# A change to a kernel

A Trainium2 kernel in raw Bass. Each change is traced through the code before it is run; then its result is given, and at the end why.

## The inputs

From the reference program:

~~~python
D_MODEL = 1024
BATCH = 1
SEQ = 256
DEPTH = 2
ATT_HEADS = 8
ATT_HEAD_DIM = 64
ATT_WIDTH = ATT_HEADS * ATT_HEAD_DIM
MLSTM_HEADS = 4
MLSTM_HEAD_DIM = 128
MLSTM_WIDTH = MLSTM_HEADS * MLSTM_HEAD_DIM
CONV_WIDTH = 4
GMLP_GROUPS = 4
GMLP_GROUP_DIM = 128
GMLP_WIDTH = GMLP_GROUPS * GMLP_GROUP_DIM
CHUNK = 128
D_FF = 2816
FFN_RES = 0.5
N_BRANCH = 3
EPS = 1e-6
SPLITS = (3 * ATT_WIDTH, ATT_HEADS,
          2 * MLSTM_WIDTH, MLSTM_WIDTH, MLSTM_HEADS, MLSTM_HEADS, MLSTM_WIDTH,
          2 * GMLP_WIDTH, N_BRANCH * D_MODEL)
D_IN = 3 * ATT_WIDTH + ATT_HEADS + 3 * MLSTM_WIDTH + 2 * MLSTM_HEADS + MLSTM_WIDTH + 2 * GMLP_WIDTH + N_BRANCH * D_MODEL
kernel_name = 'hybrid_fox_mlstm_gmlp_macaron'
_drawn_inputs = setup_inputs
def setup_inputs(seed: int = 0) -> dict:
    key = jax.random.key(seed)
    ks = jax.random.split(key, 25)
    f32 = jnp.float32
    def nrm(k, shape, scale):
        return jax.random.normal(k, shape, f32) * scale
    def gain(k, shape):
        return 1.0 + 0.02 * jax.random.normal(k, shape, f32)
    out_scale = (2 * DEPTH) ** -0.5
    return {
        'x': nrm(ks[0], (BATCH, SEQ, D_MODEL), 1.0),
        'norm_ffn1': gain(ks[1], (DEPTH, D_MODEL)),
        'ffn1_gate': nrm(ks[2], (DEPTH, D_MODEL, D_FF), D_MODEL ** -0.5),
        'ffn1_up': nrm(ks[3], (DEPTH, D_MODEL, D_FF), D_MODEL ** -0.5),
        'ffn1_down': nrm(ks[4], (DEPTH, D_FF, D_MODEL), D_FF ** -0.5 * out_scale),
        'norm_mix': gain(ks[5], (DEPTH, D_MODEL)),
        'w_in': nrm(ks[6], (DEPTH, D_MODEL, D_IN), D_MODEL ** -0.5),
        'b_f_att': jnp.linspace(1.0, 5.0, ATT_HEADS, dtype=f32)[None, :] + nrm(ks[7], (DEPTH, ATT_HEADS), 0.1),
        'b_i_ml': nrm(ks[8], (DEPTH, MLSTM_HEADS), 0.1),
        'b_f_ml': jnp.linspace(3.0, 6.0, MLSTM_HEADS, dtype=f32)[None, :] + nrm(ks[9], (DEPTH, MLSTM_HEADS), 0.1),
        'conv_ml': nrm(ks[10], (DEPTH, CONV_WIDTH, 2 * MLSTM_WIDTH), CONV_WIDTH ** -0.5),
        'norm_ml_head': gain(ks[11], (DEPTH, MLSTM_WIDTH)),
        'norm_gmlp': gain(ks[12], (DEPTH, GMLP_WIDTH)),
        'w_spatial': nrm(ks[13], (DEPTH, GMLP_GROUPS, CHUNK, CHUNK), CHUNK ** -0.5),
        'b_spatial': 1.0 + nrm(ks[14], (DEPTH, GMLP_GROUPS, CHUNK), 0.1),
        'w_br_att': nrm(ks[15], (DEPTH, ATT_WIDTH, D_MODEL), ATT_WIDTH ** -0.5),
        'w_br_ml': nrm(ks[16], (DEPTH, MLSTM_WIDTH, D_MODEL), MLSTM_WIDTH ** -0.5),
        'w_br_gmlp': nrm(ks[17], (DEPTH, GMLP_WIDTH, D_MODEL), GMLP_WIDTH ** -0.5),
        'w_out': nrm(ks[18], (DEPTH, D_MODEL, D_MODEL), D_MODEL ** -0.5 * out_scale),
        'norm_ffn2': gain(ks[19], (DEPTH, D_MODEL)),
        'ffn2_gate': nrm(ks[20], (DEPTH, D_MODEL, D_FF), D_MODEL ** -0.5),
        'ffn2_up': nrm(ks[21], (DEPTH, D_MODEL, D_FF), D_MODEL ** -0.5),
        'ffn2_down': nrm(ks[22], (DEPTH, D_FF, D_MODEL), D_FF ** -0.5 * out_scale),
        'norm_final': gain(ks[23], (D_MODEL,)),
    }
def setup_inputs(seed=0):
    import zlib
    import numpy as np
    out = dict(_drawn_inputs(seed))
    spreads = {}
    factors = {'norm_ffn1': 8.0,
     'norm_mix': 4.808,
     'b_i_ml': 64.0,
     'norm_ml_head': 64.0,
     'norm_gmlp': 27.357,
     'norm_ffn2': 8.0,
     'norm_final': 8.4,
     'b_spatial': 3.741}
    for name, (base, spread) in spreads.items():
        noise = np.random.default_rng([zlib.crc32(name.encode()), seed]).standard_normal(out[name].shape)
        drawn = base * np.exp(spread * noise) if base else spread * noise
        out[name] = __import__('jax').numpy.asarray(drawn.astype(out[name].dtype))
    for name, factor in factors.items():
        out[name] = (out[name] * factor).astype(out[name].dtype)
    return out
~~~

## The kernel

This version passes the check below. Parts that the changes do not touch are left out, as marked.

~~~python
from contextlib import ExitStack
import concourse.bass as bass
from concourse import mybir
F32 = mybir.dt.float32
F32R = mybir.dt.float32r
BF16 = mybir.dt.bfloat16
ALU = mybir.AluOpType
ACT = mybir.ActivationFunctionType
AX = mybir.AxisListType
P = 128
EPS = 1e-6
NEG = -1e30
RING = 3
LOAD_INC = 96
class Chain:
    def __init__(self, engine, sem, layer, per_layer):
        self.engine, self.sem, self.n, self.per_layer = engine, sem, 0, per_layer
        self.base = layer * per_layer
    def __call__(self, instruction):
        instruction.then_inc(self.sem, 1)
        self.n += 1
        self.engine.wait_ge(self.sem, self.base + self.n)
    def end(self):
        assert self.n == self.per_layer, (self.n, self.per_layer)
def trunk(nc, x, norm_ffn1, ffn1_gate, ffn1_up, ffn1_down, norm_mix, w_in, b_f_att, b_i_ml, b_f_ml,
# ... lines 26 to 28 left out
    S = x.shape[1]
    NT = S // P
    KD = D // P
    AH = b_f_att.shape[1]
    MH = b_i_ml.shape[1]
    AW, MW = w_br_att.shape[1], w_br_ml.shape[1]
    DH = AW // AH
    NTAP = conv_ml.shape[1]
    CB = 512
    WB = 256
    NB = DFF // WB
    NGATE = 3 * D // CB
    MF, MI, AF = 0, 32, 64
    SMALL = AF + AH
    GROUP = 3 * CB + AH
    assert NT == 2 and KD == 8 and AW == MW == CB and AH == 2 * MH and DH == 64 and GROUP == 3 * CB + 2 * MH
    FFN_UNITS = 3 * NB
    U_SMALL = FFN_UNITS
    U_WI = U_SMALL + 2
    U_GATE = U_WI + 18
    U_BR = U_GATE + 2 * NGATE
    U_OUT = U_BR + 6
# ... lines 51 to 53 left out
    ATT_SCALE = DH ** -0.5
    ML_SCALE = float(P) ** -0.5
    TURN_BANKS, MERGED_BANKS = (4, 6), (2, 4)
    PROWS = 2 * MH + NTAP * KD
    with ExitStack() as ctx:
        def sb(name, shape, dt=F32):
            return ctx.enter_context(nc.sbuf_tensor(name, shape, dt))
        def sem(name):
            return ctx.enter_context(nc.semaphore(name))
        ps = ctx.enter_context(nc.psum_tensor("ps", [P, 8, 512], F32))
        xs = sb("xs", [P, NT, D])
        xT_hi = sb("xT_hi", [P, KD, S], F32R)
        xT_lo = sb("xT_lo", [P, KD, S], F32R)
# ... lines 67 to 69 left out
        featT = sb("featT", [P, 6, 4, S])
        tokv = sb("tokv", [P, 3, NT, CB])
        gates = sb("gates", [P, NGATE, NT, CB])
# ... lines 73 to 76 left out
        z_rows = sb("z_rows", [P, S])
# ... lines 78 to 85 left out
        wsT = sb("wsT", [P, 4, P])
        lcol = sb("lcol", [P, PROWS])
        lb = sb("lb", [P, 1])
        ident = sb("ident", [P, P])
        ident16 = sb("ident16", [P, P], BF16)
# ... lines 91 to 97 stand in the diff
        h = gates[:, 0, 1, :].rearrange("p (t n) -> p t n", t=NT)
        hT_hi = [yT_hi[:, 0, i:i + 2, :] for i in (0, 2)]
        hT_lo = [yT_lo[:, 0, i:i + 2, :] for i in (0, 2)]
        xhat = scr[:, 0:2 * D].rearrange("p (t n) -> p t n", t=NT)
# ... lines 102 to 110 left out
        w_intra = scr[:, 1024:2048].rearrange("p (c n) -> p c n", c=2)
# ... lines 112 to 119 left out
        prow = gates[0:PROWS, 2, 0, 0:P]
        squared = gates[:, 3:5].rearrange("p b t n -> p b (t n)")
        ssq, rstd = tiny[:, 0:2], tiny[:, 2:4]
# ... lines 123 to 125 left out
        negmax, rsum = tiny[:, 16:24], tiny[:, 24:32]
        rinv = tiny[:, 32:40]
        n_state = tiny[:, 40:44]
        w_inter = tiny[:, 44:48]
        den, rden = tiny[:, 48:56], tiny[:, 56:64]
# ... lines 131 to 137 stand in the diff
        const_ready, masks_ready = sem("const_ready"), sem("masks_ready")
        par_turned, lcol_ready, wsT_copied, wsT_ready = sem("par_turned"), sem("lcol_ready"), sem("wsT_copied"), sem("wsT_ready")
        hi_ready = sem("hi_ready")
        lo_ready = sem("lo_ready")
        unit_done = sem("unit_done")
        x_ready, ssq_ready, rstd_ready, xhat_ready = sem("x_ready"), sem("ssq_ready"), sem("rstd_ready"), sem("xhat_ready")
        ones_ready = sem("ones_ready")
        xT_turned, xT_hi_ready, xT_lo_ready = sem("xT_turned"), sem("xT_hi_ready"), sem("xT_lo_ready")
# ... lines 146 to 152 stand in the diff
        gelu_v_done, gelu_u_done, gssq_ready, grstd_ready, vhat_ready = (
            sem("gelu_v_done"), sem("gelu_u_done"), sem("gssq_ready"), sem("grstd_ready"), sem("vhat_ready"))
        z_ready, expz_ready, exp1_ready, lnz_ready, ls_ready = (
            sem("z_ready"), sem("expz_ready"), sem("exp1_ready"), sem("lnz_ready"), sem("ls_ready"))
        spatial_done, gm_gained, gm_y_ready, gm_hi_ready, gm_lo_ready = (
            sem("spatial_done"), sem("gm_gained"), sem("gm_y_ready"), sem("gm_hi_ready"), sem("gm_lo_ready"))
        rows_ready, rexp_ready, conv_ready, mlqk_ready = sem("rows_ready"), sem("rexp_ready"), sem("conv_ready"), sem("mlqk_ready")
        decay_done, rT_done, w_intra_ready, rT_ready = sem("decay_done"), sem("rT_done"), sem("w_intra_ready"), sem("rT_ready")
        kq_done, k_turned, k_tok_ready, qk_ready, v_w_ready = (
            sem("kq_done"), sem("k_turned"), sem("k_tok_ready"), sem("qk_ready"), sem("v_w_ready"))
        state_done, intra_done, c_state_ready, n_state_ready = sem("state_done"), sem("intra_done"), sem("c_state_ready"), sem("n_state_ready")
        inter_done, h_num_ready, hsq_ready, hssq_ready, hrstd_ready, hn_ready = (
            sem("inter_done"), sem("h_num_ready"), sem("hsq_ready"), sem("hssq_ready"), sem("hrstd_ready"), sem("hn_ready"))
        ml_turned, so_ready, ml_y_ready, ml_hi_ready, ml_lo_ready = (
            sem("ml_turned"), sem("so_ready"), sem("ml_y_ready"), sem("ml_hi_ready"), sem("ml_lo_ready"))
# ... lines 168 to 174 stand in the diff
            def at(ap, layer):
                return ap[bass.ds(layer, 1)]
            def load(layer, j, slot, parts, turn=0):
                sp.wait_ge(lo_ready, UNITS * layer + j + RING * turn + 1)
                for dst, src in parts:
                    sp.dma_start(dst, src).then_inc(raw_loaded[slot], LOAD_INC // len(parts))
            def gate_up(layer, j, slot, wg, wu, half, t, turn=0):
                dst = w_raw[:, slot, :].rearrange("p (k n) -> p k n", k=4)
# ... lines 183 to 185 left out
            def down(layer, j, slot, wd, t, turn=0):
                dst = w_raw[:, slot, :].rearrange("p (k n) -> p k n", k=2)
# ... lines 188 to 202 left out
            def w_in_block(layer, j, slot, col, half, turn=0):
                dst = w_raw[:, slot, :].rearrange("p (k n) -> p k n", k=4)
                src = at(w_in, layer).rearrange("o (k p) n -> p (o k) n", p=P)[:, 4 * half:4 * half + 4, bass.ds(col, CB)]
                load(layer, j, slot, [(dst[:, k:k + 2, :], src[:, k:k + 2, :]) for k in (0, 2)], turn)
            def rows256(layer, j, slot, w, r):
                dst = w_raw[:, slot, :].rearrange("p (k n) -> p k n", k=2)
# ... lines 209 to 212 left out
            with sp.Fori(0, DEPTH, 1) as l:
# ... lines 214 to 230 left out
                for half in range(2):
                    j = U_SMALL + half
                    dst = w_raw[:, j % RING, 0:4 * SMALL].rearrange("p (k n) -> p k n", k=4)
# ... lines 234 to 318 left out
        def _(act):
            def split(layer, j, turn=0, width=2048):
                slot = j % RING
                act.wait_ge(raw_loaded[slot], LOAD_INC * (UNITS // RING * layer + j // RING + turn + 1))
                act.wait_ge(unit_done, UNITS * layer + j + RING * turn + 1)
                nc.scalar.copy(w_hi[:, slot, 0:width], w_raw[:, slot, 0:width]).then_inc(hi_ready, 1)
            def pe_has(layer, j, turn=0):
                act.wait_ge(unit_done, UNITS * layer + j + RING * turn + RING + 1)
            def turn_in(group, banks=TURN_BANKS, parts=range(4)):
                for i in parts:
                    t, q = i // 2, i % 2
                    act.wait_ge(xT_turned, 4 * group + i + 1)
                    src = ps[:, banks[t] + q, :].rearrange("p (c n) -> p c n", c=4)
                    nc.scalar.copy(xT_hi[:, 4 * q:4 * q + 4, t * P:(t + 1) * P], src).then_inc(xT_hi_ready, 1)
# ... lines 333 to 337 left out
            def silus(layer, call, b, t):
                act.wait_ge(gu0_done, NB * call + t + 1)
                nc.scalar.activation(silu[:, 0, :], ps[:, 4, 0:WB], ACT.Silu, scale=rstd[:, 0:1]).then_inc(silu_done, 1)
            def silu1():
                nc.scalar.activation(silu[:, 1, :], ps[:, 5, 0:WB], ACT.Silu, scale=rstd[:, 1:2]).then_inc(silu_done, 1)
            def hT(call, t, last=0):
                act.wait_ge(hT_turned, NB * call + t + 1)
                nc.scalar.copy(hT_hi[last], ps[:, 6 + last, :].rearrange("p (k n) -> p k n", k=2)).then_inc(hT_hi_ready, 1)
            def ffn(l, call, b, n, next_width=2048):
                split(l, b + RING)
                act.wait_ge(rstd_ready, 2 * n + 2)
# ... lines 349 to 358 left out
                with act.Fori(1, NB - 1, 1) as t:
                    block(t)
                    split(l, b + 3, t)
                    split(l, b + 4, t)
                block(NB - 1)
# ... lines 364 to 392 stand in the diff
                        if b == 4:
                            act.wait_ge(ml_lo_ready, l + 1)
                        act.wait_ge(gate0_done, NGATE * l + b + 1)
# ... lines 396 to 418 stand in the diff
                    order(nc.scalar.activation(rows, z_rows[0:SMALL, :], ACT.Abs))
                    nc.scalar.activation(rows, rows, ACT.Exp, scale=-1.0).then_inc(expz_ready, 1)
                    act.wait_ge(exp1_ready, l + 1)
                    nc.scalar.activation(rows, rows, ACT.Ln).then_inc(lnz_ready, 1)
                def row_exp():
                    act.wait_ge(rows_ready, l + 1)
                    nc.scalar.activation(r_row[0:MH, :], r_row[0:MH, :], ACT.Exp).then_inc(rexp_ready, 1)
                def ml_silu():
# ... lines 427 to 433 stand in the diff
                    act.wait_ge(decay_done, l + 1)
                    nc.scalar.activation(w_intra, ps[:, 6:8, :], ACT.Exp).then_inc(w_intra_ready, 1)
                def ml_k_tok():
                    act.wait_ge(k_turned, l + 1)
                    nc.scalar.copy(k_tok, ps[:, 1, :]).then_inc(k_tok_ready, 1)
                def ml_state():
                    act.wait_ge(state_done, l + 1)
                    nc.scalar.copy(c_state, ps[:, 1, :]).then_inc(c_state_ready, 1)
                def ml_squares():
                    act.wait_ge(h_num_ready, l + 1)
                    nc.scalar.activation(ml_y, scr[:, 2560:3584], ACT.Square).then_inc(hsq_ready, 1)
                def ml_hi():
                    act.wait_ge(ml_y_ready, l + 1)
                    nc.scalar.copy(yT_hi[:, 1].rearrange("p c t -> p (c t)"), ml_y).then_inc(ml_hi_ready, 1)
                def gm_hi():
                    act.wait_ge(gm_y_ready, l + 1)
                    nc.scalar.copy(yT_hi[:, 2].rearrange("p c t -> p (c t)"), gm_y).then_inc(gm_hi_ready, 1)
                def att_exp(p):
                    act.wait_ge(max_ready, 4 * l + p + 1)
                    for e in range(2):
                        for t in range(2):
                            src = ps[:, 2 + e, 0:256] if t else ps[:, 2 + e, 256:384]
                            dst = prob[:, 512 * e:512 * e + 256] if t else prob[:, 512 * e + 256:512 * e + 384]
                            c = 4 * (p % 2) + 2 * e + t
                            nc.scalar.activation(dst, src, ACT.Exp, bias=negmax[:, c:c + 1],
                                                 accum_out=rsum[:, c:c + 1]).then_inc(prob_ready, 1)
                def att_probT(p):
                    act.wait_ge(p_turned, 4 * l + p + 1)
                    dst = probT.rearrange("p (e n) -> p e n", e=2)[:, :, 0:384]
                    nc.scalar.copy(dst, ps[:, 2:4, 0:384]).then_inc(probT_ready, 1)
                def att_yT():
# ... lines 465 to 480 stand in the diff
                split(l, U_FFN2 - 1 + RING)
                ffn(l, 2 * l + 1, U_FFN2, 3 * l + 2)
                order.end()
            squares(3 * DEPTH)
        @block.vector
        def _(dve):
            dve.sem_inc(lo_ready, RING)
            def split(layer, j, turn=0, width=2048):
                slot = j % RING
                dve.wait_ge(hi_ready, UNITS * layer + j + RING * turn + 1)
                nc.vector.tensor_tensor(w_lo[:, slot, 0:width], w_raw[:, slot, 0:width],
                                        w_hi[:, slot, 0:width].bitcast(F32), ALU.subtract).then_inc(lo_ready, 1)
            def pe_has(layer, j, turn=0):
                dve.wait_ge(unit_done, UNITS * layer + j + RING * turn + RING + 1)
# ... lines 495 to 506 left out
            def gained(t, q):
                sl = slice(512 * q, 512 * q + 512)
                nc.vector.tensor_tensor(xhat[:, t, sl], xs[:, t, sl], gain[:, sl], ALU.mult).then_inc(xhat_ready, 1)
            def normed(n, t, q):
                dve.wait_ge(rstd_ready, 2 * n + t + 1)
                sl = slice(512 * q, 512 * q + 512)
                nc.vector.scalar_tensor_tensor(out=xhat[:, t, sl], in0=xs[:, t, sl], scalar=rstd[:, t:t + 1],
                                               in1=gain[:, sl], op0=ALU.mult, op1=ALU.mult).then_inc(xhat_ready, 1)
            def have_gain(n):
                dve.wait_ge(gain_loaded, 16 * (n + 1))
            def lo_in(group, i, banks=TURN_BANKS):
                t, q = i // 2, i % 2
                dve.wait_ge(xT_hi_ready, 4 * group + i + 1)
                src = ps[:, banks[t] + q, :].rearrange("p (c n) -> p c n", c=4)
                sl = (slice(None), slice(4 * q, 4 * q + 4), slice(t * P, (t + 1) * P))
                nc.vector.tensor_tensor(xT_lo[sl], src, xT_hi[sl].bitcast(F32), ALU.subtract).then_inc(xT_lo_ready, 1)
            def hidden(call, t):
                for i in range(NT):
                    dve.wait_ge(silu_done, 2 * NB * call + 2 * t + i + 1)
                    nc.vector.scalar_tensor_tensor(out=h[:, i, :], in0=ps[:, 4 + i, WB:2 * WB], scalar=rstd[:, i:i + 1],
                                                   in1=silu[:, i, :], op0=ALU.mult, op1=ALU.mult).then_inc(h_ready, 1)
# ... lines 528 to 531 left out
            def ffn(l, call, b, next_width=2048):
# ... lines 533 to 539 left out
                with dve.Fori(1, NB - 1, 1) as t:
                    block(t)
                    split(l, b + 3, t)
                    split(l, b + 4, t)
                block(NB - 1)
                hT(call, NB - 1, 1)
                split(l, b + FFN_UNITS, 0, next_width)
# ... lines 547 to 554 stand in the diff
                have_x(3 * l, 1)
                for t in range(NT):
                    for q in range(2):
                        gained(t, q)
# ... lines 559 to 562 left out
                ffn(l, 2 * l, 0, 4 * SMALL)
                split(l, FFN_UNITS + 1, 0, 4 * SMALL)
                n = 3 * l + 1
                for t in range(NT):
                    for q in range(2):
# ... lines 568 to 584 stand in the diff
                        for c in chunks:
                            if back == 0:
                                ins = nc.vector.tensor_scalar(mlqk[:, c, :], ml_raw[:, c, :], taps[j][:, c:c + 1], None, ALU.mult)
# ... lines 588 to 595 left out
                def gm_scale_v():
                    dve.wait_ge(grstd_ready, l + 1)
                    for t in range(NT):
                        ins = nc.vector.tensor_scalar(gm_v[:, t, :], gm_v[:, t, :], grstd[:, t:t + 1], None, ALU.mult)
                    ins.then_inc(vhat_ready, 1)
                def log_sigmoid():
                    dve.wait_ge(par_turned, l + 1)
                    nc.vector.tensor_copy(lcol[:, :], ps[:, 4, 0:PROWS]).then_inc(lcol_ready, 1)
                    nc.vector.tensor_copy(wsT[:, :, :].rearrange("p g s -> p (g s)"), ps[:, 6, :]).then_inc(wsT_copied, 1)
# ... lines 605 to 611 stand in the diff
                    nc.vector.scalar_tensor_tensor(out=ls_rows[0:SMALL, :], in0=z_rows[0:SMALL, :], scalar=0.0,
                                                   in1=ls_rows[0:SMALL, :], op0=ALU.min, op1=ALU.subtract).then_inc(ls_ready, 1)
                def row_scans():
# ... lines 615 to 627 left out
                    nc.vector.tensor_scalar(m, m, -1.0, None, ALU.mult).then_inc(rows_ready, 1)
                    order(nc.vector.tensor_tensor_scan(negc[AF:AF + AH, :], ls_rows[AF:AF + AH, :], ls_rows[AF:AF + AH, :], 0.0, ALU.add, ALU.bypass))
                    nc.vector.tensor_scalar(negc[AF:AF + AH, :], negc[AF:AF + AH, :], -1.0, None, ALU.mult).then_inc(negc_ready, 1)
                def gm_mix():
# ... lines 632 to 641 left out
                    nc.vector.tensor_tensor(gm_y, gm_y, gm_u, ALU.mult).then_inc(gm_y_ready, 1)
# ... lines 643 to 647 left out
                def gm_lo():
# ... lines 649 to 651 left out
                def ml_weights():
# ... lines 653 to 661 left out
                def ml_n_state():
                    dve.wait_ge(state_done, l + 1)
                    nc.vector.tensor_copy(n_state, ps[:, 7, 0:MH]).then_inc(n_state_ready, 1)
                def ml_outputs():
# ... lines 666 to 682 left out
                def ml_head_norm():
# ... lines 684 to 688 left out
                def ml_gain():
# ... lines 690 to 696 left out
                def ml_lo():
# ... lines 698 to 700 left out
                def att_max(p):
                    dve.wait_ge(score_done, 4 * l + p + 1)
                    nm = negmax[:, 4 * (p % 2):4 * (p % 2) + 4].rearrange("p (e t) -> p e t", e=2)
                    nc.vector.tensor_reduce(nm[:, :, 1:2], ps[:, 2:4, 0:256], AX.X, ALU.max, negate=True)
                    nc.vector.tensor_reduce(nm[:, :, 0:1], ps[:, 2:4, 256:384], AX.X, ALU.max, negate=True).then_inc(max_ready, 1)
                def att_y(p):
                    c = 4 * (p % 2)
                    dve.wait_ge(prob_ready, 16 * l + 4 * p + 4)
                    order(nc.vector.reciprocal(rinv[:, c:c + 4], rsum[:, c:c + 4]))
                    dve.wait_ge(pv_done, 4 * l + p + 1)
                    for t in range(NT):
                        r = rinv[:, c:c + 4].rearrange("p (e t) -> p e t", e=2)[:, :, t:t + 1].to_broadcast([P, 2, DH])
                        dst = y_tok[:, t, 128 * p:128 * p + 128].rearrange("p (e d) -> p e d", e=2)
                        ins = nc.vector.tensor_tensor(dst, ps[:, 2:4, 384 + DH * t:384 + DH * t + DH], r, ALU.mult)
                    ins.then_inc(y_tok_ready, 1)
# ... lines 716 to 720 left out
                def merge(r, o):
                    t, half = o // 2, o % 2
# ... lines 723 to 727 left out
                    dst = merged[:, t, 512 * half:512 * half + 512]
                    first = dst if r == 0 else mtmp[:, o % 2, :]
                    nc.vector.scalar_tensor_tensor(out=first, in0=g, scalar=1.0, in1=ps[:, 4 + o, :],
                                                   op0=ALU.add, op1=ALU.mult).then_inc(br_evac, 1)
                    if r:
                        dve.wait_ge(br_evac, 12 * l + 4 * r + o + 1)
                        ins = nc.vector.tensor_tensor(dst, dst, mtmp[:, o % 2, :], ALU.add)
                        if r == 2:
                            ins.then_inc(merged_ready, 1)
                        else:
# ... lines 738 to 746 stand in the diff
                        36: [lambda o=o: merge(2, o) for o in range(4)]}
# ... lines 748 to 753 stand in the diff
                    lo_in(4 * l + 2, i, MERGED_BANKS)
                for j in range(U_OUT - 2, U_OUT + 2):
                    split(l, j + RING)
# ... lines 757 to 783 left out
        def _(pe):
            pe.sem_inc(unit_done, RING)
            def mm3(dst, x_hi, x_lo, w_h, w_l, first, last, feature_major=False):
                for i, (a, b) in enumerate(((x_hi, w_h), (x_hi, w_l), (x_lo, w_h))):
                    if feature_major:
                        a, b = b, a
                    ins = nc.tensor.matmul(dst, a, b, start=first and i == 0, stop=last and i == 2, skip_group_check=True)
                return ins
# ... lines 792 to 814 left out
            def have_xT(group, i):
                pe.wait_ge(xT_lo_ready, 4 * group + i + 1)
# ... lines 817 to 864 left out
            with pe.Fori(0, DEPTH, 1) as l:
# ... lines 866 to 869 left out
                def feature_block(j, half, bank, turns):
                    begin(l, j, turns)
                    slot = j % RING
                    for c in range(4):
                        for k in range(4):
                            kk = 4 * half + k
                            wk = slice(512 * k + P * c, 512 * k + P * c + P)
                            ins = mm3(ps[:, bank + c // 2, 256 * (c % 2):256 * (c % 2) + 256], xT_hi[:, kk, :], xT_lo[:, kk, :],
# ... lines 878 to 886 stand in the diff
                        ins = mm3(ps[0:SMALL, 7, 0:S], xT_hi[:, 4 * half + k, :], xT_lo[:, 4 * half + k, :],
                                  w_hi[:, j % RING, wk], w_lo[:, j % RING, wk], half == 0 and k == 0, half == 1 and k == 3,
                                  feature_major=True)
                    ins.then_inc(unit_done, 1)
                pe.wait_ge(par_loaded, 16 * 8 * (l + 1))
# ... lines 892 to 904 stand in the diff
                    for t in range(NT):
                        for k in range(4):
                            xk = (slice(None), 4 + k, slice(t * P, (t + 1) * P))
                            wk = slice(512 * k, 512 * k + 512)
                            ins = mm3(ps[:, 4 + t, :], xT_hi[xk], xT_lo[xk], w_hi[:, slot, wk], w_lo[:, slot, wk], False, k == 3)
                    ins.then_inc(unit_done, 1)
                mm = nc.tensor.matmul
                def spatial():
                    pe.wait_ge(wsT_ready, l + 1)
# ... lines 914 to 918 left out
                                     wsT[:, g4, :], start=True, stop=True)
                    ins.then_inc(spatial_done, 1)
                def decay():
# ... lines 922 to 928 stand in the diff
                           start=True, stop=False, skip_group_check=True)
                        for hd in range(MH):
                            mm(ps[:, 6 + c, P * hd:P * hd + P], head_sel[:, hd, :], negm[:, P * c:P * c + P],
# ... lines 932 to 951 left out
                def state_intra():
                    pe.wait_ge(k_tok_ready, l + 1)
                    pe.wait_ge(v_w_ready, l + 1)
                    for hd in range(MH):
                        sl = slice(P * hd, P * hd + P)
                        mm(ps[:, 1, sl], k_tok[:, sl], v_w[:, sl], start=True, stop=True)
                        ins = mm(ps[:, 7, hd:hd + 1], k_tok[:, sl], tok16[:, 3, hd:hd + 1], start=True, stop=True)
                    ins.then_inc(state_done, 1)
                    pe.wait_ge(qk_ready, l + 1)
                    for c, bank in ((0, 0), (1, 6)):
# ... lines 962 to 975 stand in the diff
                    ins.then_inc(inter_done, 1)
                def turn_heads():
                    pe.wait_ge(hn_ready, l + 1)
                    for hd in range(MH):
                        for c in range(2):
                            ins = nc.tensor.transpose(ps[:, hd // 2, 256 * (hd % 2) + P * c:256 * (hd % 2) + P * c + P],
                                                      hm[:, c, P * hd:P * hd + P], ident[:, :])
# ... lines 983 to 989 stand in the diff
                    for e in range(2):
                        for t in range(NT):
                            dst = ps[:, 2 + e, 0:256] if t else ps[:, 2 + e, 256:384]
                            keys = P * (t + 1)
                            hp = slice(DH * e, DH * e + DH)
                            mm(dst, qT[hp, p, P * t:P * t + P], kT[hp, p, 0:keys], start=True, stop=False, skip_group_check=True)
                            mm(dst, head_sel[:, 2 * p + e, :], negc[:, 0:keys], start=False, stop=False, skip_group_check=True)
                            ins = mm(dst[:, keys - P:keys], ident16[:, :], mask_q[:, :], start=False, stop=True, skip_group_check=True)
                    ins.then_inc(score_done, 1)
                def turn_p(p):
                    pe.wait_ge(prob_ready, 16 * l + 4 * p + 4)
                    for e in range(2):
                        for i in range(3):
                            ins = nc.tensor.transpose(ps[:, 2 + e, P * i:P * i + P], prob[:, 512 * e + P * i:512 * e + P * i + P], ident[:, :])
                    ins.then_inc(p_turned, 1)
                def pv(p):
                    pe.wait_ge(probT_ready, 4 * l + p + 1)
                    for e in range(2):
                        hd = 2 * p + e
                        v = lambda c: att_v[:, c, DH * hd:DH * hd + DH]
                        pt = lambda i: probT[:, 512 * e + P * i:512 * e + P * i + P]
                        mm(ps[:, 2 + e, 384:384 + DH], pt(2), v(0), start=True, stop=True)
                        mm(ps[:, 2 + e, 384 + DH:512], pt(0), v(0), start=True, stop=False)
                        ins = mm(ps[:, 2 + e, 384 + DH:512], pt(1), v(1), start=False, stop=True)
                    ins.then_inc(pv_done, 1)
                def turn_y():
                    pe.wait_ge(y_tok_ready, 4 * l + 4)
                    for c in range(4):
                        for t in range(NT):
                            ins = nc.tensor.transpose(ps[:, 2 + c // 2, 256 * (c % 2) + P * t:256 * (c % 2) + P * t + P],
# ... lines 1020 to 1027 stand in the diff
                    for half in range(2):
# ... lines 1029 to 1035 stand in the diff
                        for f in work.get(U_GATE + 2 * b + half - U_SMALL, []):
                            f()
                for r, ready in enumerate((gm_lo_ready, ml_lo_ready, att_lo_ready)):
                    pe.wait_ge(ready, l + 1)
                    if r == 0:
                        pe.wait_ge(gate_evac, 12 * (l + 1))
                        pe.wait_ge(ml_y_ready, l + 1)
                    for a in range(2):
                        j = U_BR + 2 * r + a
                        begin(l, j)
                        for o in range(4):
                            t, half = o // 2, o % 2
# ... lines 1048 to 1097 left out
~~~

## The check

Each version is built for the chip and then run in the instruction-level simulator with its race detector on. The run must end, and the outputs must be finite and agree with the reference within bounds. A version can fail by a data race, a semaphore race, a deadlock, NaN or inf, wrong values, a read of memory that it has not written, or a refusal by the build. The simulator fills memory that was never written with NaN and refuses most reads of bytes that still belong to an earlier tile.

## Change 1, to the kernel above

~~~diff
--- before.py
+++ after.py
@@ -91,7 +91,8 @@
         mask_q = sb("mask_q", [P, P], BF16)
         mask_k = sb("mask_k", [P, P], BF16)
         zeros16 = sb("zeros16", [P, 512], BF16)
-        ones = sb("ones", [P, 1])
+        ones = sb("ones", [P, P])
+        rstd_row = sb("rstd_row", [P, S])
         tok16 = sb("tok16", [P, 4, MH])
         tiny = sb("tiny", [P, 96])
         silu = gates[:, 0, 0, :].rearrange("p (t n) -> p t n", t=NT)
@@ -131,7 +132,8 @@
         hssq, hrstd = tiny[:, 64:72], tiny[:, 72:80]
         m_prev = tiny[0:MH, 80:81]
         li_row = r_row[:, S:2 * S]
-        dtmp = tiny[:, 84:88]
+        dtmp, half_rstd = tiny[:, 84:88], tiny[:, 88:90]
+        diag = gates[:, 5, 0, 0:S].rearrange("p (t n) -> p t n", t=NT)
         x_loaded, par_loaded, gain_loaded = sem("x_loaded"), sem("par_loaded"), sem("gain_loaded")
         raw_loaded = [sem(f"raw_loaded{i}") for i in range(RING)]
         bias_cleared = sem("bias_cleared")
@@ -146,7 +148,8 @@
         acc_done = sem("acc_done")
         gu0_done, silu_done, h_ready = sem("gu0_done"), sem("silu_done"), sem("h_ready")
         hT_turned, hT_hi_ready, hT_lo_ready = sem("hT_turned"), sem("hT_hi_ready"), sem("hT_lo_ready")
-        proj_evac = sem("proj_evac")
+        feat_evac, tok_evac = sem("feat_evac"), sem("tok_evac")
+        diag_ready, rstd_row_done, rstd_row_ready = sem("diag_ready"), sem("rstd_row_done"), sem("rstd_row_ready")
         gate0_done, gate_evac = sem("gate0_done"), sem("gate_evac")
         br_done, br_evac, merged_ready = sem("br_done"), sem("br_evac"), sem("merged_ready")
         dve_chain, act_chain, pool_chain = sem("dve_chain"), sem("act_chain"), sem("pool_chain")
@@ -168,7 +171,7 @@
         score_done, max_ready, prob_ready, p_turned, probT_ready, pv_done, y_tok_ready = (
             sem("score_done"), sem("max_ready"), sem("prob_ready"), sem("p_turned"), sem("probT_ready"), sem("pv_done"), sem("y_tok_ready"))
         y_turned, att_hi_ready, att_lo_ready = sem("y_turned"), sem("att_hi_ready"), sem("att_lo_ready")
-        qk_scaled, negc_ready, out_stored = sem("qk_scaled"), sem("negc_ready"), sem("out_stored")
+        negc_ready, out_stored = sem("negc_ready"), sem("out_stored")
         block = ctx.enter_context(nc.Block())
         @block.sync
         def _(sp):
@@ -364,29 +367,28 @@
                 hT(call, NB - 1, 1)
                 split(l, b + FFN_UNITS, 0, next_width)
                 split(l, b + FFN_UNITS + 1, 0, next_width)
-            act.sem_inc(proj_evac, 3)
+            act.sem_inc(tok_evac, 1)
             for j in range(2):
                 split(0, j)
             with act.Fori(0, DEPTH, 1) as l:
-                order = Chain(act, act_chain, l, 3)
+                order = Chain(act, act_chain, l, 4)
                 squares(3 * l, [0])
                 turn_in(4 * l)
                 squares(3 * l, [1])
                 split(l, 2)
                 ffn(l, 2 * l, 0, 3 * l, 4 * SMALL)
                 squares(3 * l + 1)
-                turn_in(4 * l + 1, parts=(0, 1))
+                turn_in(4 * l + 1)
                 split(l, FFN_UNITS - 1 + RING)
-                turn_in(4 * l + 1, parts=(2, 3))
-                def projection(c, g):
-                    pe_has(l, U_WI + 2 * c + 1, 2 * g)
-                    if c < 2:
-                        dst, bank = featT[:, 2 * g + c].rearrange("p c t -> p (c t)"), 2 * c
-                    else:
-                        dst, bank = tokv[:, g].rearrange("p t n -> p (t n)"), 4
-                    nc.scalar.copy(dst, ps[:, bank:bank + 2, :].rearrange("p b n -> p (b n)")).then_inc(proj_evac, 1)
+                act.wait_ge(rstd_ready, 2 * (3 * l + 1) + 2)
+                order(nc.scalar.mul(half_rstd, rstd, 0.5))
+                def projection(g):
+                    pe_has(l, U_WI + 5, 2 * g)
+                    for t in range(NT):
+                        ins = nc.scalar.activation(tokv[:, g, t, :], ps[:, 4 + t, :], ACT.Copy, scale=rstd[:, t:t + 1])
+                    ins.then_inc(tok_evac, 1)
                 def gate_tile(b, t):
-                    nc.scalar.activation(gates[:, b, t, :], ps[:, 4 + t, :], ACT.Tanh, scale=0.5).then_inc(gate_evac, 1)
+                    nc.scalar.activation(gates[:, b, t, :], ps[:, 4 + t, :], ACT.Tanh, scale=half_rstd[:, t:t + 1]).then_inc(gate_evac, 1)
                 def step(s, work):
                     if U_GATE <= s < U_BR and (s - U_GATE) % 2:
                         b = (s - U_GATE) // 2
@@ -396,23 +398,23 @@
                         gate_tile(b, 0)
                         pe_has(l, s)
                         gate_tile(b, 1)
-                    if U_WI <= s < U_GATE and (s - U_WI) % 2:
-                        projection((s - U_WI) // 2 % 3, (s - U_WI) // 6)
+                    if U_WI <= s < U_GATE and (s - U_WI) % 6 == 5:
+                        projection((s - U_WI) // 6)
                     split(l, s + RING)
                     work()
                 def gm_gelu_u():
-                    act.wait_ge(proj_evac, 9 * l + 11)
+                    act.wait_ge(feat_evac, 6 * l + 8)
                     nc.scalar.activation(gm_u, gm_u, ACT.Gelu_apprx_tanh).then_inc(gelu_u_done, 1)
                 def gm_gelu_v():
-                    act.wait_ge(proj_evac, 9 * l + 12)
+                    act.wait_ge(tok_evac, 3 * l + 4)
                     nc.scalar.activation(gm_v[:, :, :], gm_v[:, :, :], ACT.Gelu_apprx_tanh).then_inc(gelu_v_done, 1)
                     act.wait_ge(gelu_v_done, l + 1)
                     order(nc.scalar.activation(hm[:, 0, :], gm_v[:, 0, :], ACT.Square, accum_out=gssq[:, 0:1]))
                     nc.scalar.activation(hm[:, 1, :], gm_v[:, 1, :], ACT.Square,
                                          accum_out=gssq[:, 1:2]).then_inc(gssq_ready, 1)
-                def scale_q():
-                    act.wait_ge(proj_evac, 9 * l + 4)
-                    nc.scalar.mul(featT[:, 0], featT[:, 0], ATT_SCALE).then_inc(qk_scaled, 1)
+                def rstd_rows():
+                    act.wait_ge(rstd_row_done, l + 1)
+                    nc.scalar.copy(rstd_row[:, :], ps[:, 5, 0:S]).then_inc(rstd_row_ready, 1)
                 def log1p():
                     act.wait_ge(z_ready, l + 1)
                     rows = ls_rows[0:SMALL, :]
@@ -427,7 +429,7 @@
                     act.wait_ge(conv_ready, l + 1)
                     nc.scalar.activation(mlqk[:, :, :], mlqk[:, :, :], ACT.Silu).then_inc(mlqk_ready, 1)
                 def ml_out_gate():
-                    act.wait_ge(proj_evac, 9 * l + 10)
+                    act.wait_ge(feat_evac, 6 * l + 7)
                     order(nc.scalar.activation(so, so, ACT.Tanh, scale=0.5))
                     nc.scalar.activation(so, so, ACT.Copy, scale=0.5, bias=0.5).then_inc(so_ready, 1)
                 def ml_decay():
@@ -465,16 +467,16 @@
                     act.wait_ge(y_turned, l + 1)
                     nc.scalar.copy(yT_hi[:, 0].rearrange("p c t -> p (c t)"),
                                    ps[:, 2:4, :].rearrange("p b n -> p (b n)")).then_inc(att_hi_ready, 1)
-                work = {1: [log1p], 2: [row_exp], 4: [scale_q], 14: [ml_silu], 16: [ml_out_gate], 18: [gm_gelu_u],
+                work = {1: [rstd_rows, log1p], 2: [row_exp], 14: [ml_silu], 16: [ml_out_gate], 18: [gm_gelu_u],
                         19: [ml_decay], 20: [lambda: att_exp(0), ml_k_tok], 21: [lambda: att_probT(0), ml_state],
-                        22: [gm_gelu_v], 23: [lambda: att_exp(1), ml_squares], 24: [lambda: att_probT(1)],
-                        25: [ml_hi], 26: [lambda: att_exp(2)], 27: [lambda: att_probT(2), gm_hi],
+                        22: [gm_gelu_v], 23: [lambda: att_exp(1)], 24: [lambda: att_probT(1), ml_squares],
+                        26: [lambda: att_exp(2), ml_hi], 27: [lambda: att_probT(2)], 28: [gm_hi],
                         29: [lambda: att_exp(3)], 30: [lambda: att_probT(3)], 33: [att_yT]}
-                for i in range(U_OUT - U_SMALL):
+                for i in range(U_OUT - U_SMALL - 1):
                     step(U_SMALL + i, lambda i=i: [f() for f in work.get(i, [])])
                 turn_in(4 * l + 2, MERGED_BANKS)
-                for a in range(3):
-                    split(l, U_OUT + a + RING)
+                for j in range(U_OUT - 1, U_OUT + 3):
+                    split(l, j + RING)
                 squares(3 * l + 2, [0])
                 turn_in(4 * l + 3)
                 squares(3 * l + 2, [1])
@@ -547,8 +549,9 @@
             dve.wait_ge(x_loaded, 32)
             dve.sem_inc(x_ready, NT)
             split(0, 0)
+            dve.sem_inc(feat_evac, 2)
             nc.vector.memset(ones[:, :], 1.0).then_inc(ones_ready, 1)
-            DVE_PER_LAYER = 40
+            DVE_PER_LAYER = 41
             with dve.Fori(0, DEPTH, 1) as l:
                 order = Chain(dve, dve_chain, l, DVE_PER_LAYER)
                 have_gain(3 * l)
@@ -568,17 +571,26 @@
                         residual(l, n, FFN_UNITS - 1, t, q)
                 have_gain(n)
                 have_x(n, 1)
-                normed(n, 0, 0)
-                normed(n, 0, 1)
-                lo_in(4 * l + 1, 0)
-                lo_in(4 * l + 1, 1)
-                normed(n, 1, 0)
-                normed(n, 1, 1)
-                lo_in(4 * l + 1, 2)
-                lo_in(4 * l + 1, 3)
+                for t in range(NT):
+                    for q in range(2):
+                        gained(t, q)
+                for i in range(4):
+                    lo_in(4 * l + 1, i)
+                dve.wait_ge(rstd_ready, 2 * n + 2)
+                for t in range(NT):
+                    ins = nc.vector.tensor_scalar(diag[:, t, :], ident[:, :], rstd[:, t:t + 1], None, ALU.mult)
+                ins.then_inc(diag_ready, 1)
                 split(l, FFN_UNITS - 1 + RING)
+                def projection(c, g):
+                    pe_has(l, U_WI + 2 * c + 1, 2 * g)
+                    if c == 0 and g == 0:
+                        dve.wait_ge(rstd_row_ready, l + 1)
+                    nc.vector.scalar_tensor_tensor(
+                        out=featT[:, 2 * g + c], in0=ps[:, 2 * c:2 * c + 2, :].rearrange("p b (h t) -> p (b h) t", h=2),
+                        scalar=ATT_SCALE if c == 0 and g == 0 else 1.0, in1=rstd_row[:, :].unsqueeze(1).to_broadcast([P, 4, S]),
+                        op0=ALU.mult, op1=ALU.mult).then_inc(feat_evac, 1)
                 def conv(chunks):
-                    dve.wait_ge(proj_evac, 9 * l + 3 + 4 + chunks[0] // MH)
+                    dve.wait_ge(feat_evac, 6 * l + 2 + 3 + chunks[0] // MH)
                     taps = [lcol[:, 2 * MH + j * KD:2 * MH + (j + 1) * KD] for j in range(NTAP)]
                     for j in reversed(range(NTAP)):
                         back = NTAP - 1 - j
@@ -605,7 +617,9 @@
                     pe_has(l, U_SMALL + 1)
                     dve.wait_ge(par_loaded, 16 * 8 * (l + 1))
                     dve.wait_ge(masks_ready, 1)
-                    nc.vector.tensor_scalar(z_rows[0:SMALL, :], ps[0:SMALL, 7, 0:S], lb[0:SMALL, 0:1], None, ALU.add).then_inc(z_ready, 1)
+                    dve.wait_ge(rstd_row_ready, l + 1)
+                    order(nc.vector.tensor_tensor(z_rows[0:SMALL, :], ps[0:SMALL, 7, 0:S], rstd_row[0:SMALL, :], ALU.mult))
+                    nc.vector.tensor_scalar(z_rows[0:SMALL, :], z_rows[0:SMALL, :], lb[0:SMALL, 0:1], None, ALU.add).then_inc(z_ready, 1)
                     dve.wait_ge(expz_ready, l + 1)
                     nc.vector.tensor_scalar(ls_rows[0:SMALL, :], ls_rows[0:SMALL, :], 1.0, None, ALU.add).then_inc(exp1_ready, 1)
                     dve.wait_ge(lnz_ready, l + 1)
@@ -738,9 +752,9 @@
                             order(ins)
                 work = {1: [log_sigmoid], 2: [row_scans], 10: [lambda: conv([0, 1])], 11: [lambda: conv([2, 3])],
                         12: [lambda: conv([4, 5])], 13: [lambda: conv([6, 7])], 19: [ml_rows_turned],
-                        20: [lambda: att_max(0), ml_weights], 21: [ml_n_state], 22: [lambda: att_y(0), gm_scale_v, ml_outputs],
-                        23: [lambda: att_max(1), ml_head_norm], 25: [lambda: att_y(1), ml_gain, ml_lo],
-                        26: [lambda: att_max(2), gm_mix], 27: [gm_lo], 28: [lambda: att_y(2)], 29: [lambda: att_max(3)],
+                        20: [lambda: att_max(0), ml_weights], 21: [ml_n_state], 22: [lambda: att_y(0), gm_scale_v],
+                        23: [lambda: att_max(1), ml_outputs], 24: [ml_head_norm], 25: [lambda: att_y(1)],
+                        26: [lambda: att_max(2), ml_gain], 27: [ml_lo, gm_mix], 28: [lambda: att_y(2), gm_lo], 29: [lambda: att_max(3)],
                         31: [lambda: att_y(3)], 33: [att_yT],
                         32: [lambda o=o: merge(0, o) for o in range(4)],
                         34: [lambda o=o: merge(1, o) for o in range(4)],
@@ -748,6 +762,9 @@
                 for i in range(U_OUT - U_SMALL - 1):
                     if i != 36:
                         split(l, U_SMALL + i + RING)
+                    w = U_SMALL + i - U_WI
+                    if 0 <= w < 18 and w % 6 in (1, 3):
+                        projection(w % 6 // 2, w // 6)
                     for f in work.get(i, []):
                         f()
                 for i in range(4):
@@ -878,9 +895,9 @@
                                       w_hi[:, slot, wk], w_lo[:, slot, wk], half == 0 and k == 0 and c % 2 == 0,
                                       half == 1 and k == 3, feature_major=True)
                     ins.then_inc(unit_done, 1)
-                have_xT(4 * l + 1, 3)
                 for half in range(2):
                     j = U_SMALL + half
+                    have_xT(4 * l + 1, 2 + half)
                     begin(l, j)
                     for k in range(4):
                         wk = slice(SMALL * k, SMALL * k + SMALL)
@@ -892,13 +909,17 @@
                 for g in range(4):
                     nc.tensor.transpose(ps[:, 6, P * g:P * g + P], spat_in[:, g, :], ident[:, :])
                 nc.tensor.transpose(ps[:, 4, 0:PROWS], prow, ident[0:PROWS, 0:PROWS]).then_inc(par_turned, 1)
+                pe.wait_ge(diag_ready, l + 1)
+                pe.wait_ge(ones_ready, 1)
+                nc.tensor.matmul(ps[:, 5, 0:S], ones[:, :], diag.rearrange("p t n -> p (t n)"), start=True, stop=True).then_inc(rstd_row_done, 1)
                 with pe.Fori(0, 3, 1) as g:
                     for c in range(4):
                         if c % 2 == 0:
-                            pe.wait_ge(proj_evac, 9 * l + 3 * g + c // 2 + 1)
+                            pe.wait_ge(feat_evac, 6 * l + 2 * g + c // 2 + 1)
                         feature_block(U_WI + c, c % 2, c - c % 2, 2 * g)
-                    pe.wait_ge(proj_evac, 9 * l + 3 * g + 3)
+                    pe.wait_ge(tok_evac, 3 * l + g + 1)
                     pe.wait_ge(lcol_ready, l + 1)
+                    pe.wait_ge(rstd_row_ready, l + 1)
                     tok_block(l, U_WI + 4, 0, 4, lambda t: None, gate0_done, 2 * g)
                     begin(l, U_WI + 5, 2 * g)
                     slot = (U_WI + 5) % RING
@@ -922,7 +943,7 @@
                     pe.wait_ge(rows_ready, l + 1)
                     pe.wait_ge(masks_ready, 1)
                     pe.wait_ge(wsT_copied, l + 1)
-                    pe.wait_ge(proj_evac, 9 * l + 11)
+                    pe.wait_ge(feat_evac, 6 * l + 8)
                     for c in range(2):
                         bank = ps[:, 6 + c, :]
                         mm(bank, g_row[:, P * c:P * c + P], head_sel[:, 0:MH, :].rearrange("p h t -> p (h t)"),
@@ -962,14 +983,14 @@
                         for hd in range(MH):
                             sl = slice(P * hd, P * hd + P)
                             mm(ps[:, bank, sl], w_intra[:, c, sl], ml_v[:, c, sl], start=True, stop=True)
+                def denominators():
+                    pe.wait_ge(n_state_ready, l + 1)
+                    for c in range(2):
+                        for hd in range(MH):
+                            mm(ps[:, 7, 8 + 4 * c + hd:9 + 4 * c + hd], w_intra[:, c, P * hd:P * hd + P], ones[:, 0:1],
+                               start=True, stop=True)
                 def inter():
                     pe.wait_ge(c_state_ready, l + 1)
-                    pe.wait_ge(n_state_ready, l + 1)
-                    pe.wait_ge(ones_ready, 1)
-                    for c in range(2):
-                        for hd in range(MH):
-                            mm(ps[:, 7, 8 + 4 * c + hd:9 + 4 * c + hd], w_intra[:, c, P * hd:P * hd + P], ones[:, :],
-                               start=True, stop=True)
                     for hd in range(MH):
                         mm(ps[:, 1, P * hd:P * hd + P], mlqk[:, hd, P:S], c_state[:, P * hd:P * hd + P], start=True, stop=True)
                         ins = mm(ps[:, 7, 16 + hd:17 + hd], mlqk[:, hd, P:S], n_state[:, hd:hd + 1], start=True, stop=True)
@@ -983,7 +1004,6 @@
                     ins.then_inc(ml_turned, 1)
                 def score(p):
                     if p == 0:
-                        pe.wait_ge(qk_scaled, l + 1)
                         pe.wait_ge(negc_ready, l + 1)
                     if p:
                         pe.wait_ge(y_tok_ready, 4 * l + p)
@@ -1020,8 +1040,9 @@
                                                       y_tok[:, t, P * c:P * c + P], ident[:, :])
                     ins.then_inc(y_turned, 1)
                 work = {20: [lambda: score(0), key_query], 21: [lambda: turn_p(0), state_intra],
-                        22: [lambda: pv(0), inter], 23: [lambda: score(1)], 24: [lambda: turn_p(1)],
-                        25: [lambda: pv(1), turn_heads, spatial], 26: [lambda: score(2)], 27: [lambda: turn_p(2)], 28: [lambda: pv(2)],
+                        22: [lambda: pv(0), denominators], 23: [lambda: score(1), inter], 24: [lambda: turn_p(1)],
+                        25: [lambda: pv(1)], 26: [lambda: score(2), turn_heads, spatial], 27: [lambda: turn_p(2)],
+                        28: [lambda: pv(2)],
                         29: [lambda: score(3)], 30: [lambda: turn_p(3)], 31: [lambda: pv(3)], 33: [turn_y]}
                 decay()
                 for b in range(NGATE):
@@ -1029,7 +1050,7 @@
                         def wait_tile(t):
                             if half == 0 and b == 0:
                                 if t == 0:
-                                    pe.wait_ge(proj_evac, 9 * l + 12)
+                                    pe.wait_ge(tok_evac, 3 * l + 4)
                             elif half == 0:
                                 pe.wait_ge(gate_evac, 12 * l + 2 * (b - 1) + t + 1)
                         tok_block(l, U_GATE + 2 * b + half, half, 4, wait_tile, gate0_done)
~~~

### Trace

1. Hunks in order.
- `ones` grows to `[P, P]`; `rstd_row` `[P, S]` is new.
- `half_rstd` is `tiny[:, 88:90]`; `diag` is `gates[:, 5, 0, 0:S]`.
- `proj_evac` becomes `feat_evac` and `tok_evac`; `diag_ready`, `rstd_row_done` and `rstd_row_ready` are new; `qk_scaled` goes.
- ACT: the chain is 4 per layer, `turn_in(4 * l + 1)` runs whole, `half_rstd` is formed, projection shrinks to the token blocks, the tanh scale changes, `rstd_rows` replaces `scale_q`, and work moves.
- DVE: the chain is 41, `gained` replaces `normed`, `diag` is built, the feature projections move here, `z_rows` takes two instructions, and work moves.
- PE: `have_xT` moves inside the SMALL loop as `2 + half`; an extra matmul goes to bank 5; waits are renamed; `denominators` splits from `inter`; work moves.

2. Chains. ACT orders in printed code: `half_rstd`, the `gm_gelu_v` square, the `log1p` Abs and the `ml_out_gate` Tanh, which is 4. DVE gains exactly one `order`, the `z_rows` multiply, so 40 becomes 41. Both counts agree.

3. `feat_evac`: it starts at 2 and gains 6 per layer. At l=0 PE waits for 1, 2 (g=0), 3, 4 (g=1) and 5, 6 (g=2). Evacuations 3 and 4 are those of g=0, 5 and 6 those of g=1, 7 and 8 those of g=2. At l=1 the first wait is 7, which means g=2, c=0 of layer 0 was evacuated. `conv([0, 1])` waits for 5, featT index 2 (g=1, c=0). DVE makes that one at w=7, so i=9, before the conv at i=10. `conv([4, 5])` waits for 6, made at i=11, before i=12. The output gate waits for 7 (index 4) and gelu_u for 8 (index 5). All match.

4. `tok_evac`: it starts at 1 and gains 3 per layer. PE waits for 3l+g+1, so g=1 waits for 2, made by the g=0 evacuation at s = U_WI+5. The gates and `gm_gelu_v` wait for 3l+4, all three done. That closes.

5. The rstd row. `ones` (128x128) times `diag` (128x256) puts rstd of token n in every row of column n: M=128, N=256, one bank, fp32. `ones_ready` and `diag_ready` are both waited for. Is bank 5 free? Its last contents are the transpose i=1. DVE reads them in `lo_in(4 * l + 1, 1)`, and by this point PE has passed `have_xT(4 * l + 1, 3)` from half=1. ACT copies bank 5 and increments `rstd_row_ready`, and PE waits for that before `tok_block` writes bank 5. `diag` shares no bytes with `squared` (blocks 3 and 4), `silu`, `h` (block 0) or `prow` (block 2). Gate block 5 is written much later. Aliases in the omitted lines cannot be checked.

6. New operands. DVE's projection has one PSUM tensor input and one SBUF broadcast input, fp32 out, which is allowed: the PSUM page limits a VectorE instruction to one PSUM tensor input. `in0` is viewed `[P, 4, S]`, matching `featT[:, i]`. `half_rstd` is written by the ordered mul before any gate tile, after the wait for rstd count 6l+4.

7. Now the moved wait. Before, `have_xT(4 * l + 1, 3)` stood ahead of both SMALL units. Now half=0 runs `have_xT(4 * l + 1, 2)`, that is `pe.wait_ge(xT_lo_ready, 4 * group + 3)`. Is the SBUF data complete? Half 0 reads `xT_hi[:, 0:4, :]` and its lo part, both token tiles: i=0 (t=0, q=0) and i=2 (t=1, q=0). Both are covered by a count of 3. Half 1 reads k=4..7 and waits for 4. The operands are sound.

8. Is the destination also free? The unit writes `ps[0:SMALL, 7, 0:S]`, rows 0 to 71 and columns 0 to 255 of bank 7, with start at `half == 0 and k == 0`. `TURN_BANKS` is (4, 6), and `turn_in` and `lo_in` read `ps[:, banks[t] + q, :]`. The sources are i=0 bank 4, i=1 bank 5, i=2 bank 6, i=3 bank 7. So bank 7 holds the fourth transposed piece. Its readers are the ACT copy for i=3 and DVE's `lo_in(4 * l + 1, 3)`, each reading all 128 rows and 512 columns. The count of 3 says only that i=0, 1 and 2 have been read.

9. Could something else hold PE back? `begin(l, U_SMALL)` has an omitted body; what it can need is the split of unit U_SMALL. ACT and DVE both issue that split inside `ffn` (`split(l, b + FFN_UNITS, 0, next_width)`), and unit U_SMALL+1 is also split before the turn. On DVE those increments precede `gained` and `lo_in`. The next split, `split(l, FFN_UNITS - 1 + RING)`, follows `lo_in` 3 but belongs to U_WI, two units later, so a wait for U_SMALL's weights does not reach it. `par_loaded`, `lcol_ready` and `diag_ready` all come after the SMALL units in PE order. Nothing printed orders this PE write behind the i=3 reads.

10. By hand at l=0, group 1. PE transposes i=0..3 into banks 4..7. ACT copies 0, 1, 2, 3 and DVE subtracts 0, 1, 2. `xT_lo_ready` reaches 7 and PE passes 4*1+3. DVE starts `lo_in` 3 on bank 7 while PE starts the SMALL matmul on bank 7. ACT's copy of bank 7 may also still be running, since `lo_in` 2 needs only `xT_hi_ready` 7. The Trainium skill's page on PSUM says that a TensorE write and a VectorE or ScalarE read on one bank and quadrant at the same time is a collision, and that waits must guard the bank. Here the bytes themselves overlap. The first matmul starts a group and overwrites, so `xT_lo` for k=4..7, t=1 would be formed from half-written z sums.

11. Remaining places. `z_rows` reads bank 7 after `pe_has(l, U_SMALL + 1)` and the rstd row wait. `score(0)` lost `qk_scaled`, but the scale is now in the c=0, g=0 projection, and `decay` waited for `feat_evac` 6l+8 earlier on PE. `inter` at 23 follows `denominators` at 22 in PE order, so the `n_state_ready` wait still precedes both. Moving `ml_outputs` to 23 and the later work by a step keeps their own semaphores. No cycle shows: DVE's `gained` needs only x and gain, and ACT's whole `turn_in` needs only PE's transposes.

12. Weighing. The counts, the rstd row and the operands hold. The one fault is the weakened wait before unit U_SMALL: PE writes bank 7 with no order against ACT's and DVE's reads of transpose i=3. It arises in the first layer, before any output exists. Wrong values would be a consequence, but the race detector should report the unordered accesses first. The forecast is a data race on PSUM bank 7.

Verdict before the run: it fails with a data race (chance of passing: 4 in 100).

### Result

The version failed with a data race.

~~~text
PsumBankConflict: PSUM bank conflict (core 0): PE WRITE(ps) and the earlier Activation READ(ps) both use PSUM bank 7, partitions 0-31, and nothing orders them: the earlier instruction is Activation instruction #80 and engine PE is only synchronized with Activation instructions through #79.
Prior Instruction I-1093 : ACT TensorCopy wait:S[xT_turned]>=R[Activation_tmp_1090] out=[dt.float32r@xT_hi_set+1152:[[2048, 128], [256, 4], [1, 128]]] in=[dt.float32@ps_set+3584:[[4096, 128], [1, 512]]]  update:S[xT_hi_ready]++1
Current Instruction I-3058 :  PE Matmult wait:S[lo_ready]>=R[PE_tmp_3055] out=[dt.float32@ps_set+3584:[[4096, 72], [1, 256]]] in=[dt.float32r@xT_hi_set:[[2048, 128], [1, 256]], dt.float32r@w_hi_set:[[6144, 128], [1, 72]]] start_tensor_calc=True stop_tensor_calc=False tile_size=(128, 128) tile_position=(0, 0) 
~~~

## Trying a fix

Step 8 found this, and step 10 played it out. Matmult I-3058 is the half=0 write to bank 7. TensorCopy I-1093, Activation instruction #80, is the i=3 copy; PE is synchronized only through #79. `2 + half` must become 3, because z stays in bank 7.

~~~diff
--- before.py
+++ after.py
@@ -898,5 +898,5 @@
                 for half in range(2):
                     j = U_SMALL + half
-                    have_xT(4 * l + 1, 2 + half)
+                    have_xT(4 * l + 1, 3)
                     begin(l, j)
                     for k in range(4):
~~~

Both halves now wait for the fourth `xT_lo_ready` of the group. DVE raises it after `lo_in` 3, which itself follows the ACT copy of i=3, so both readers of bank 7 precede the matmul. No count changes, and no deadlock appears, since DVE reaches `lo_in` 3 without the SMALL units. The moved head and gmlp work may still touch shared scratch whose aliases stand in left-out lines; that is the main risk. Chance of passing: 80 in 100.

The patched version passed the check.

The run confirms that waiting for the fourth count in both halves orders the bank 7 write behind the reads of i=3; the patched version was not run on a chip. This cures the fault and gives up the early start of half 0, the part of the change that was the fault. The rest of the change stays. The forecast's risk about shared scratch rested on left-out lines, and the check reported nothing there.

## Why change 1 failed

The deciding rule is the message's and that of the Trainium skill's page on PSUM: two engines on one bank and quadrant need an order. Before the change, `have_xT(4 * l + 1, 3)` ahead of both halves gave it. By that page an overlap on a chip raises an error and mostly returns wrong data to the reader, so the results on a chip can be wrong too; this version was not run on one.

The trace in hindsight. The forecast was right, by the real cause: steps 7 to 9 decided it, and step 10 traced the counts correctly.

Step 10 is false in "`xT_lo` for k=4..7, t=1": columns 0 to 255 of bank 7 hold only chunks k=4 and 5, and the write touches only rows 0 to 71. ACT's copy of bank 7 into `xT_hi`, which the step says may still be running, is exposed too, so `xT_hi` can be wrong as well as `xT_lo`.

Step 11 is false in "the later work by a step": `ml_lo` moves from 25 to 27, two steps.

Step 9 rested on the omitted `begin`; the message shows the PE instruction waiting on `lo_ready`, which did not order the ACT read. Step 5's aliases and step 11's "No cycle shows" also rested on left-out lines; the patched version keeps that code and passed the check. The trace named no second fault, and the run of the patched version showed none.

To carry over. When a wait is split so that a matmul may start on part of its input, check the destination PSUM bank as well as the operands: the lowered count, or another wait, must still put every earlier ACT and DVE access to that bank, in the quadrants that the matmul writes, before the matmul.
